# A change to a kernel

A Trainium2 kernel in raw Bass. Each change is traced through the code before it is run; then its result is given, and at the end why.

## The inputs

From the reference program:

~~~python
D_MODEL = 1024
BATCH = 1
SEQ = 512
DEPTH = 2
DEC_BATCH = 8
DEC_SEQ = 1
PAST_LEN = 2048
PAGE_SIZE = 128
N_A_LAYERS = DEPTH // 2
N_B_LAYERS = DEPTH - N_A_LAYERS
H_A = 4
DK_A = D_MODEL // 2 // H_A
DV_A = D_MODEL // H_A
QK_A = H_A * DK_A
VW_A = H_A * DV_A
GATE_RANK = 16
GATE_TAU = 16.0
GLA_CHUNK = 32
IN_A = 2 * QK_A + 2 * VW_A + GATE_RANK
H_B = 8
DH_B = D_MODEL // (2 * H_B)
DV_B = 2 * DH_B
KW_B = H_B * 2 * DH_B
VW_B = H_B * DV_B
Q_BLOCK = 128
N_EXPERTS = 16
N_GROUPS = 4
EXPERTS_PER_GROUP = N_EXPERTS // N_GROUPS
TOP_K = 2
D_FF_EXPERT = D_MODEL // 2
DEEPNORM_ALPHA = (2.0 * DEPTH) ** 0.25
DEEPNORM_BETA = (8.0 * DEPTH) ** -0.25
LN_EPS = 1e-5
RMS_EPS = 1e-6
NEG_BIG = -1e30
kernel_name = 'yoco_gla_diffattn_grouped_moe_step'
~~~

The reference program's inputs, by name, type and shape:

~~~text
x_prompt: float32 [1, 512, 1024]
x_sample: float32 [8, 1, 1024]
c_prompt: float32 [1, 1024]
c_sample: float32 [8, 1024]
state_gla: float32 [1, 8, 4, 128, 256]
cache_k: float32 [160, 128, 8, 128]
cache_v: float32 [160, 128, 8, 128]
page_table: int32 [8, 16]
w_ada: float32 [2, 1024, 6144]
b_ada: float32 [2, 6144]
ln_mix_g: float32 [2, 1024]
ln_mix_b: float32 [2, 1024]
ln_ffn_g: float32 [2, 1024]
ln_ffn_b: float32 [2, 1024]
w_in_a: float32 [1, 1024, 3088]
w_gate_up_a: float32 [1, 16, 512]
b_gate_a: float32 [1, 512]
gn_a: float32 [1, 256]
w_o_a: float32 [1, 1024, 1024]
w_ada_kv: float32 [1024, 2048]
b_ada_kv: float32 [2048]
w_kv: float32 [1024, 2048]
w_q_b: float32 [1, 1024, 1024]
lam_q1: float32 [1, 64]
lam_k1: float32 [1, 64]
lam_q2: float32 [1, 64]
lam_k2: float32 [1, 64]
subln_b: float32 [1, 128]
w_o_b: float32 [1, 1024, 1024]
w_router: float32 [1024, 16]
b_router: float32 [16]
w_exp_gate: float32 [2, 16, 1024, 512]
w_exp_up: float32 [2, 16, 1024, 512]
w_exp_down: float32 [2, 16, 512, 1024]
~~~

## The kernel

This version passes the check below. Parts that the changes do not touch are left out, as marked.

~~~python
import math
from contextlib import ExitStack, nullcontext
import numpy as np
import concourse.bass as bass
from concourse import mybir
F32 = mybir.dt.float32
I32 = mybir.dt.int32
ALU = mybir.AluOpType
ACT = mybir.ActivationFunctionType
AX = mybir.AxisListType
P = 128
D = 1024
KT = D // P
SEQ, NS = 512, 8
TOK = SEQ + NS
TILES = [(i, P) for i in range(SEQ // P)] + [(SEQ // P, NS)]
NTT = len(TILES)
PAST, PAGE = 2048, 128
PAGES = PAST // PAGE
HA, DKA, DVA, CH = 4, 128, 256, 32
HB, DHB, DVB = 8, 64, 128
NE, NG, EPG, FF = 16, 4, 4, 512
DEPTH = 2
ALPHA = (2.0 * DEPTH) ** 0.25
LN_EPS, RMS_EPS, NEG = 1e-5, 1e-6, -1e30
LAM_INIT = 0.8 - 0.6 * math.exp(-0.3 * 1)
# ... lines 27 to 33 stand in the diff
def m_semaphore(nc, name):
    s = nc.alloc_semaphore(name=name)
    held.append(s)
    return nullcontext(s)
def free_semaphores(nc):
    nc.all_engine_barrier()
    nc.clear_and_free_semaphores(list(held))
    held.clear()
    nc.all_engine_barrier()
class Mem:
    pass
def rows_of(ap3, i, n):
    return ap3[0:n, i, :]
def allocate(nc, ctx):
# ... lines 48 to 62 left out
    m.idx = sb("idx", [P, SLOT_TILES], I32)
    m.texp = sb("texp", [1, SLOT_TILES + 1], I32)
    m.full = sb("full", [1, SLOT_TILES], I32)
    m.small = sb("small", [P, 512])
    m.W = sb("arena_w", [P, 24576])
    m.R = sb("arena_r", [P, 9984])
    m.ps = [ctx.enter_context(nc.psum_tensor(f"ps{i}", [P, 512], F32)) for i in range(8)]
    m.psd = lambda n: m.ps[n]
    m.modD = nc.dram_tensor("mod_rows", (NVEC, NS + 1, D), F32).ap()
    m.xmD = nc.dram_tensor("xm_rows", (TOK, D), F32).ap()
# ... lines 73 to 85 left out
def wait(eng, sem, value):
    if not isinstance(value, int) or value > 0:
        eng.wait_ge(sem, value)
# ... lines 89 to 92 left out
def stage_constants(nc, ctx, m):
    s_z = ctx.enter_context(m_semaphore(nc, "const_filled"))
    s_id = ctx.enter_context(m_semaphore(nc, "ident_ok"))
    with nc.Block() as block:
        @block.gpsimd
        def _(g):
# ... lines 99 to 103 left out
            nc.gpsimd.affine_select(out=m.ident[:, :], in_=m.ident[:, :], compare_op=ALU.not_equal, fill=1.0,
                                    base=0, pattern=[[-1, P]], channel_multiplier=1).then_inc(s_id, 1)
# ... lines 106 to 117 left out
def stage_ada(nc, ctx, m, a):
    sem = lambda n: ctx.enter_context(m_semaphore(nc, n))
    c_in, ct_ps, ct_ok = sem("ada_c_in"), sem("ada_ct_ps"), sem("ada_ct_ok")
    w_in = [sem(f"ada_w_in{u}") for u in range(2)]
    b_in = [sem(f"ada_b_in{u}") for u in range(2)]
    mm, ev, copied, summed = (sem(f"ada_{n}") for n in ("mm", "ev", "copied", "summed"))
# ... lines 124 to 135 left out
    with nc.Block() as block:
        @block.sync
        def _(sp):
            sp.dma_start(crow[0:NS, :], a["c_sample"]).then_inc(c_in, 16)
            sp.dma_start(m.R[NS:NS + 1, 0:D], a["c_prompt"]).then_inc(c_in, 16)
            def load(src, i, u, n2):
                sp.dma_start(w[u], pw[src][bass.ds(2 * i + u, 1)].rearrange("a p k n -> p (a k) n")).then_inc(w_in[u], 16)
                sp.dma_start(brow[u], pb[src][bass.ds(2 * i + u, 1)].to_broadcast([NS + 1, D])).then_inc(b_in[u], 16)
            for src, v0, pairs in parts:
# ... lines 145 to 148 left out
                def body(i):
                    for u in range(2):
                        sp.wait_ge(mm, 2 * i + (v0 + u - 1))
                        sp.wait_ge(ev, 2 * i + (v0 + u - 1))
# ... lines 153 to 161 left out
        def _(pe):
# ... lines 163 to 169 left out
            def body(i, v0):
                for u in range(2):
                    pe.wait_ge(w_in[u], 16 * i + 8 * v0 + 16)
                    for n in range(2):
                        last = sample_parts(nc, m, m.ps[n], ct, w[u][:, :, n * 512:(n + 1) * 512])
                    last.then_inc(mm, 1)
                    pe.wait_ge(copied, 2 * i + (v0 + u + 1))
                    if not (v0 == 0 and u == 0 and isinstance(i, int) and i == 0):
                        pe.wait_ge(ev, 2 * i + (v0 + u))
# ... lines 179 to 192 left out
        def _(v):
# ... lines 194 to 197 left out
            def body(i, v0):
                for u in range(2):
# ... lines 200 to 206 left out
                    last.then_inc(ev, 1)
# ... lines 208 to 214 left out
        def _(s):
            def copy(v):
                s.wait_ge(mm, v + 1)
# ... lines 218 to 222 left out
            def store(v, u):
                s.wait_ge(ev, v + 1)
                s.dma_start(m.modD[bass.ds(v, 1)].rearrange("a b n -> (a b) n"), out[u]).then_inc(st[u], 16)
# ... lines 226 to 237 left out
def stage_modulate(nc, ctx, m, name, vec, nvec, have=0, load_x=None, keep_rows=False, ahead=()):
    sem = lambda n: ctx.enter_context(m_semaphore(nc, f"{name}_{n}"))
    mod_in, gate_in, x_in, xm_ok, tr, cp = (sem(n) for n in ("mod_in", "gate_in", "x_in", "xm_ok", "transposed", "copied"))
    rows_out = [sem(f"rows_out{u}") for u in range(2)]
    xm = [m.R[:, u * D:(u + 1) * D] for u in range(2)]
    with nc.Block() as block:
        @block.sync
        def _(sp):
            if not have:
                modulation_rows(sp, m, vec, 0, 2, mod_in)
            if load_x is not None:
                sp.dma_start(m.x[:, 0:NTT - 1, :], load_x[0].rearrange("b (i p) n -> p (b i) n", p=P)).then_inc(x_in, 16)
                sp.dma_start(m.x[0:NS, NTT - 1, :], load_x[1].rearrange("b s n -> (b s) n")).then_inc(x_in, 16)
# ... lines 251 to 263 left out
        def _(v):
            if not have:
                v.wait_ge(mod_in, 32)
            if load_x is not None:
                v.wait_ge(x_in, 32)
# ... lines 269 to 297 left out
def stage_gla_project(nc, ctx, m, a, ahead):
    sem = lambda n: ctx.enter_context(m_semaphore(nc, f"glap_{n}"))
    w_in = [loaded for _, _, loaded in ahead]
# ... lines 301 to 316 left out
    with nc.Block() as block:
        @block.sync
        def _(sp):
            for c in range(6):
                if c >= 2:
# ... lines 322 to 325 left out
                    sp.dma_start(m.wr[c % 2], w_src[:, :, c * 512:(c + 1) * 512]).then_inc(w_in[c % 2], 16)
# ... lines 327 to 332 left out
        def _(pe):
            for c in range(2):
                pe.wait_ge(w_in[c], 16)
# ... lines 336 to 359 left out
            for c in range(4):
                pe.wait_ge(w_in[c % 2], 16 * (c // 2 + 2))
# ... lines 362 to 401 left out
        def _(v):
            v.wait_ge(gd_mm, 1)
            nc.vector.tensor_copy(gd[:, 0:SEQ], m.ps[0][0:16, :])
            nc.vector.tensor_copy(gd[:, SEQ:TOK], m.ps[1][0:16, 0:NS]).then_inc(gd_ev, 1)
# ... lines 406 to 421 left out
def stage_gla_prompt(nc, ctx, m, a):
    sem = lambda n: ctx.enter_context(m_semaphore(nc, f"gla_{n}"))
    fill_ok, tab_ok, zero_ok = sem("fill_ok"), sem("tab_ok"), sem("zero_ok")
    dif_ok, exp_ok, fac_ok, kl_tr, kl_ok, at_mm, at_ok, ds_mm, s_ok, o_mm, o_ev, s_out = (
        sem(n) for n in ("dif_ok", "exp_ok", "fac_ok", "kl_tr", "kl_ok", "at_mm", "at_ok", "ds_mm", "s_ok", "o_mm",
                         "o_ev", "s_out"))
# ... lines 428 to 431 left out
    def take(*shape):
        v = view(m.R, off[0], *shape)
        off[0] += int(np.prod(shape))
        return v
# ... lines 436 to 439 left out
    S = [view(m.W, u * D, HA, DVA) for u in range(2)]
# ... lines 441 to 446 left out
    def odd_even(t):
        pairs = t.rearrange("p h (a b t) -> p h a b t", b=2, t=CH)
        return pairs[:, :, :, 0, :], pairs[:, :, :, 1, :]
    with nc.Block() as block:
        @block.gpsimd
        def _(g):
# ... lines 453 to 456 left out
            nc.gpsimd.affine_select(out=tri, in_=tri, compare_op=ALU.is_ge, fill=0.0, base=0, pattern=[[1, P]],
                                    channel_multiplier=-1).then_inc(tab_ok, 1)
        @block.vector
        def _(v):
            V = nc.vector
            def differences(i):
# ... lines 463 to 480 left out
                V.tensor_tensor(dlast[u], cum[u][:, :, P - 1:P].to_broadcast([P, HA, P]), cum[u], ALU.subtract).then_inc(dif_ok, 1)
            def products(i):
# ... lines 483 to 491 left out
                for n, y in enumerate((k, q)):
                    half = halves(L2[u])[:, :, n, :]
                    V.tensor_tensor(half, halves(y)[:, :, n, :], half, ALU.mult)
                V.tensor_tensor(QE[u], q, QE[u], ALU.mult).then_inc(fac_ok, 1)
            def scores(i):
                v.wait_ge(at_mm, i + 1)
                wait(v, o_mm, i - 1)
                V.tensor_tensor(ats[i % 2], at_ps[i % 2], tri.unsqueeze(1).to_broadcast([P, HA, P]), ALU.mult).then_inc(at_ok, 1)
            def state(i):
                v.wait_ge(ds_mm, i + 1)
                for h in range(HA):
                    new, ds = S[(i + 1) % 2][:, h, :], m.ps[4 + h // 2][:, (h % 2) * DVA:(h % 2 + 1) * DVA]
# ... lines 504 to 614 left out
        def _(sp):
            most = 2 * MIN_PAIRS * P
            sp.dma_start(m.yD[most:SLOTS, :].rearrange("(t p) n -> p t n", p=P),
                         m.lnr[:, 0:1, :].to_broadcast([P, (SLOTS - most) // P, D])).then_inc(y_fill, 16)
# ... lines 619 to 622 left out
def stage_gla_sample(nc, ctx, m, a):
    sem = lambda n: ctx.enter_context(m_semaphore(nc, f"glas_{n}"))
    st_in = [sem(f"st_in{n}") for n in range(NS // 2)]
    eg_ok, sel_ok, dg_ok, vb_mm, s_ok, o_mm, o_out, qs_ok = (sem(n) for n in
# ... lines 627 to 634 left out
    with nc.Block() as block:
# ... lines 636 to 645 left out
        def _(g):
            nc.gpsimd.memset(sel, 0.0).then_inc(sel_ok, 1)
            g.wait_ge(sel_ok, 1)
            nc.gpsimd.affine_select(out=sel.rearrange("r (b n) -> r b n", n=P), in_=sel.rearrange("r (b n) -> r b n", n=P),
                                    compare_op=ALU.not_equal, fill=1.0, base=0, pattern=[[-1, NS], [0, P]],
                                    channel_multiplier=1).then_inc(dg_ok, 1)
# ... lines 652 to 655 left out
        def _(v):
            nc.vector.memset(qsel, 0.0)
            v.drain()
            nc.vector.tensor_copy(qsel[:, :, 0:NS * NS:NS + 1], m.q[:, :, SEQ:TOK]).then_inc(qs_ok, 1)
# ... lines 660 to 695 left out
def stage_mix_output(nc, ctx, m, name, groups, gain, gate_r, factor, w_o, next_vec):
    sem = lambda n: ctx.enter_context(m_semaphore(nc, f"{name}_{n}"))
    gn_in, w_in, eps_ok, sq_ok, sd_ok, row_ok, tr, cp, mm, ev, sh_mm, sh_cp = (sem(n) for n in
# ... lines 699 to 708 left out
    with nc.Block() as block:
        @block.sync
        def _(sp):
            sp.dma_start(gn, gain.partition_broadcast(P)).then_inc(gn_in, 16)
            sp.dma_start(w, w_o.rearrange("(p k) n -> p k n", k=KT)).then_inc(w_in, 16)
# ... lines 714 to 746 left out
        def _(v):
# ... lines 748 to 753 left out
            def squares(n):
# ... lines 755 to 757 left out
                nc.vector.tensor_reduce(out=ss[0:r, i, :], in_=sq[n % 2][0:r, :].rearrange("p (g w) -> p g w", g=groups),
                                        axis=AX.X, op=ALU.add).then_inc(sq_ok, 1)
# ... lines 760 to 773 left out
            for n, (i, r) in enumerate(order):
                v.wait_ge(mm, n + 1)
                banks = (6, 7) if n == 0 else (4, 5) if n % 2 else (6, 7)
                ln.mixed(v, i, r, [m.ps[b] for b in banks]).then_inc(ev, 1)
# ... lines 778 to 782 left out
        def _(pe):
# ... lines 784 to 792 left out
            def project(n):
                i, r = order[n]
                pe.wait_ge(cp, n + 1)
                wait(pe, ev, n - 1)
# ... lines 797 to 800 left out
                last.then_inc(mm, 1)
            transpose(0)
            transpose(1)
            pe.wait_ge(w_in, 16)
# ... lines 805 to 812 left out
            last.then_inc(mm, 1)
# ... lines 814 to 817 left out
class LayerNorm:
    def __init__(self, nc, ctx, m, name):
        sem = lambda n: ctx.enter_context(m_semaphore(nc, f"{name}_ln_{n}"))
# ... lines 821 to 823 left out
        self.tiles = self.sds = self.scales = self.offsets = 0
    def mixed(self, v, i, r, halves):
        nc, m = self.nc, self.m
        for n in range(2):
            c = slice(n * 512, (n + 1) * 512)
# ... lines 829 to 831 left out
    def stats(self, v, i, r):
# ... lines 833 to 841 left out
        self.tiles += 1
        v.wait_ge(self.sd_ok, self.tiles)
# ... lines 844 to 855 left out
        g.wait_ge(self.gained, self.offsets)
        nc.gpsimd.tensor_tensor(m.x[0:r, i, :], m.x[0:r, i, :], m.lnr[0:r, 1, :], ALU.add).then_inc(self.done, 1)
    def scalar(self, s, i, r):
        nc, m = self.nc, self.m
        self.sds += 1
        s.wait_ge(self.var_ok, self.sds)
        nc.scalar.activation(m.rs[0:r, 0, i:i + 1], m.mv[0:r, i, 1:2], ACT.Sqrt, bias=m.small[0:r, 501:502]).then_inc(self.sd_ok, 1)
        s.wait_ge(self.bias_ok, self.sds)
        nc.scalar.activation(m.x[0:r, i, :], m.x[0:r, i, :], ACT.Identity, scale=m.rs[0:r, 0, i:i + 1],
                             bias=m.rs[0:r, 1, i:i + 1]).then_inc(self.scaled, 1)
def expert_weights(nc, ctx, m, l, a):
# ... lines 867 to 883 stand in the diff
        v = view(m.R, off[0], *shape)
        off[0] += int(np.prod(shape))
        return v
    wr, br = take(KT, 32), take(1, NE)[:, 0, :]
    shares = take(1, SEQ + 32)[:, 0, :]
    before = take(NTT + 1, NE)
    L, E, O1, O2, T, RK = (take(NTT, NE) for _ in range(6))
    GS, GM = take(NTT, NG), take(NTT, NG)
    A1, A2, A3 = (take(NTT, 1)[:, :, 0] for _ in range(3))
    G3 = take(NTT, NG)
    valid = take(NTT, 1)[:, :, 0]
    tri = take(1, P)[:, 0, :]
    w16, w4 = take(1, NE)[:, 0, :], take(1, NG)[:, 0, :]
    nt, start, end, zero16 = (take(1, NE)[:, 0, :] for _ in range(4))
# ... lines 898 to 904 stand in the diff
    slot, row = take(2, NTT), take(1, NJ)[:, 0, :]
    reached, token_at, row_hot = take(NJ, SLOT_TILES + 1), take(NJ, SLOT_TILES), take(NJ, P)
    t_e = [P, NTT, NE]
    with nc.Block() as block:
        @block.sync
        def _(sp):
            sp.dma_start(wr[:, :, 0:NE], a["w_router"].rearrange("(p k) n -> p k n", k=KT)).then_inc(w_in, 16)
# ... lines 912 to 919 stand in the diff
            nc.gpsimd.memset(tri, 1.0).then_inc(tri_ok, 1)
            nc.gpsimd.memset(valid, 0.0).then_inc(tri_ok, 1)
            g.wait_ge(tri_ok, 2)
            nc.gpsimd.affine_select(out=tri, in_=tri, compare_op=ALU.is_gt, fill=0.0, base=0, pattern=[[1, P]],
                                    channel_multiplier=-1).then_inc(tab, 1)
            nc.gpsimd.memset(valid[:, 0:NTT - 1], 1.0).then_inc(tab, 1)
# ... lines 926 to 931 stand in the diff
            nc.gpsimd.iota(tile0, pattern=[[P, SLOT_TILES + 1]], base=0, channel_multiplier=0,
                           allow_small_or_imprecise_dtypes=True).then_inc(tab, 1)
            nc.gpsimd.iota(row0, pattern=[[1, P]], base=-P, channel_multiplier=0, allow_small_or_imprecise_dtypes=True).then_inc(tab, 1)
        @block.tensor
        def _(pe):
            pe.wait_ge(w_in, 32)
            pe.wait_ge(wz_ok, 1)
            for k in range(KT):
                g = k % 4
                for bank, t0, n in ((m.ps[0], 0, SEQ), (m.ps[1], SEQ, 32)):
                    last = nc.tensor.matmul(bank[32 * g:32 * g + 32, 0:n], wr[:, k, :], m.xt[:, k, t0:t0 + n],
                                            start=(k < 4), stop=(k >= 4), tile_position=(0, 32 * g))
            last.then_inc(sh_mm, 1)
            pe.wait_ge(sh_cp, 2)
            for i, r in TILES:
                last = nc.tensor.matmul(m.ps[2][0:r, i * NE:(i + 1) * NE], shares[:, i * P:i * P + r], m.fold[:, 0:NE],
# ... lines 948 to 954 stand in the diff
            last = nc.tensor.matmul(m.ps[5][:, 0:NE], m.ones[:, :], before[:, NTT, :], start=True, stop=True)
            last.then_inc(rk_mm, 1)
            for j in range(NJ):
                pe.wait_ge(hot_ok, j + 1)
                last = nc.tensor.matmul(m.ps[4][:, 0:SLOT_TILES], row_hot[:, j, :], token_at[:, j, :],
                                        start=(j == 0), stop=(j == NJ - 1))
            last.then_inc(idx_mm, 1)
        @block.scalar
        def _(s):
            s.wait_ge(sh_mm, 1)
            nc.scalar.copy(shares[:, 0:SEQ], m.ps[0][:, :]).then_inc(sh_cp, 1)
            s.wait_ge(ev, 1)
            nc.scalar.activation(E, L, ACT.Exp).then_inc(ex_ok, 1)
        @block.vector
        def _(v):
            V = nc.vector
            def tt(out, x, y, op):
                last = V.tensor_tensor(out, x, y, op)
                v.drain()
                return last
            def bc(x):
                return x.unsqueeze(2).to_broadcast([P, NTT, x.shape[-1] if False else NE])
            V.memset(wr[:, :, NE:32], 0.0).then_inc(wz_ok, 1)
# ... lines 978 to 981 left out
            v.wait_ge(mm, 1)
            v.wait_ge(w_in, 32)
            v.drain()
            for t0, n, r in ((0, NTT - 1, P), (NTT - 1, 1, NS)):
                V.tensor_tensor(L[0:r, t0:t0 + n, :], m.ps[2][0:r, t0 * NE:(t0 + n) * NE].rearrange("p (i e) -> p i e", e=NE),
                                br[0:r, :].unsqueeze(1).to_broadcast([r, n, NE]), ALU.add)
            v.drain()
            V.tensor_reduce(out=A1, in_=L, axis=AX.X, op=ALU.max)
            v.drain()
            V.tensor_tensor(L, L, bc(A1), ALU.subtract).then_inc(ev, 1)
            v.wait_ge(ex_ok, 1)
            V.tensor_reduce(out=A2, in_=E, axis=AX.X, op=ALU.add)
            v.drain()
            V.reciprocal(A2, A2)
            v.drain()
            tt(E, E, bc(A2), ALU.mult)
            e4 = E.rearrange("p i (g e) -> p i g e", e=EPG)
            pairs = [(x, y) for x in range(EPG) for y in range(x + 1, EPG)]
            for n, (x, y) in enumerate(pairs):
# ... lines 1001 to 1007 stand in the diff
                tt(onehot, score, best.unsqueeze(2).to_broadcast([P, NTT, n]), ALU.is_equal)
                tt(onehot, onehot, weights.unsqueeze(1).to_broadcast([P, NTT, n]), ALU.mult)
                V.tensor_reduce(out=A3, in_=onehot, axis=AX.X, op=ALU.max)
                v.drain()
                tt(onehot, onehot, A3.unsqueeze(2).to_broadcast([P, NTT, n]), ALU.is_equal)
            first_of(GM, GS, A1, w4, NG)
            tt(E.rearrange("p i (g e) -> p i g e", e=EPG), e4, GM.unsqueeze(3).to_broadcast([P, NTT, NG, EPG]), ALU.mult)
            tt(E.rearrange("p i (g e) -> p i g e", e=EPG), e4, GM.unsqueeze(3).to_broadcast([P, NTT, NG, EPG]), ALU.add)
            V.tensor_scalar(E, E, -1.0, None, ALU.add)
            v.drain()
            first_of(O1, E, A1, w16, NE)
            V.scalar_tensor_tensor(out=E, in0=O1, scalar=-4.0, in1=E, op0=ALU.mult, op1=ALU.add)
            v.drain()
            first_of(O2, E, A2, w16, NE)
            tt(A3, A1, A2, ALU.add)
            V.reciprocal(A3, A3)
            v.drain()
            tt(m.wts[:, 0, :], A1, A3, ALU.mult)
            tt(m.wts[:, 1, :], A2, A3, ALU.mult)
            tt(O1, O1, bc(valid), ALU.mult)
            tt(O2, O2, bc(valid), ALU.mult)
            tt(T, O1, O2, ALU.add)
            for i in range(NTT):
# ... lines 1031 to 1039 stand in the diff
            V.memset(zero16, 1.0)
            v.drain()
# ... lines 1042 to 1076 stand in the diff
                v.drain()
                V.tensor_copy(m.dest[:, c, :], slot[:, c, :])
            slot1 = slot.rearrange("p c i -> p (c i)")
            tt(reached, slot1.unsqueeze(2).to_broadcast([P, NJ, SLOT_TILES + 1]),
               tile0.unsqueeze(1).to_broadcast([P, NJ, SLOT_TILES + 1]), ALU.is_ge)
            V.tensor_reduce(out=row, in_=reached, axis=AX.X, op=ALU.add)
            V.tensor_tensor(token_at, reached[:, :, 0:SLOT_TILES], reached[:, :, 1:SLOT_TILES + 1], ALU.subtract)
            tt(tok, tok, valid, ALU.mult)
            V.scalar_tensor_tensor(out=row, in0=row, scalar=float(-P), in1=slot1, op0=ALU.mult, op1=ALU.add)
            by_choice = token_at.rearrange("p (c i) t -> p c i t", i=NTT)
            tt(by_choice, by_choice, tok.unsqueeze(1).unsqueeze(3).to_broadcast([P, 2, NTT, SLOT_TILES]), ALU.mult)
            for j in range(NJ):
                V.tensor_scalar(row_hot[:, j, :], row0, row[:, j:j + 1], None, ALU.is_equal).then_inc(hot_ok, 1)
            v.wait_ge(idx_mm, 1)
            V.tensor_copy(m.idx[:, :], m.ps[4][:, 0:SLOT_TILES])
def stage_experts(nc, ctx, m, l, weights):
    sem = lambda n: ctx.enter_context(m_semaphore(nc, f"moe{l}_{n}"))
    x_in, y_out = ([sem(f"{n}{u}") for u in range(2)] for n in ("x_in", "y_out"))
    x_tr, x_cp, gu_mm, zeroed, e_ok, h_ok, h_tr, h_cp, d_mm, y_v, y_s = (sem(n) for n in
        ("x_tr", "x_cp", "gu_mm", "zeroed", "e_ok", "h_ok", "h_tr", "h_cp", "d_mm", "y_v", "y_s"))
    NT = SLOT_TILES
    FT = FF // P
    wg, wu, wd = (buf for _, buf, _, _, _ in weights)
    wg_in, wu_in, wd_in = (loaded for _, _, _, loaded, _ in weights)
# ... lines 1101 to 1109 left out
    def tiles(eng, step):
        pairs = eng.value_load(m.texp[0:1, NT:NT + 1], min_val=0, max_val=NT // 2 - MIN_PAIRS) + MIN_PAIRS
        for t in range(4):
            step(t // 2, t % 2, t)
        with eng.Fori(2, pairs - 1) as i:
            for u in range(2):
                step(i, u, None)
        step(pairs - 1, 0, None)
        step(pairs - 1, 1, LAST)
        return pairs
    with nc.Block() as block:
# ... lines 1121 to 1136 stand in the diff
                if t is None or t >= 2:
                    g.wait_ge(x_tr, 2 * i + u - 1)
                nc.gpsimd.tensor_copy(ixc[u], m.idx[:, bass.ds(2 * i + u, 1)])
                g.drain()
                g.indirect_dma_start(out=xg[u], out_offset=None, in_=m.xmD,
                                     in_offset=bass.IndirectOffsetOnAxis(ap=ixc[u], axis=0)).then_inc(x_in[u], 16)
            pairs = tiles(g, step)
            for u in range(2):
                g.wait_ge(y_out[u], 16 * pairs)
        @block.tensor
        def _(pe):
            def x_transpose(i, u, first):
                pe.wait_ge(x_in[u], 16 * i + 16)
                if not first:
# ... lines 1151 to 1162 left out
            def both_halves(done, full, product):
                product(0).then_inc(done, 1)
                with pe.If_ne(full.val, 0):
# ... lines 1166 to 1168 left out
            def is_full(tile):
                return pe.value_load(m.full[0:1, tile], min_val=0, max_val=1)
            def down(u, n, wd_value, full):
# ... lines 1172 to 1183 left out
                both_halves(d_mm, full, product)
            def step(i, u, t):
                n = 2 * i + u
                full = is_full(bass.ds(n, 1))
# ... lines 1188 to 1198 left out
                both_halves(gu_mm, full, product)
                if t != 0:
                    full = is_full(bass.ds(n - 1, 1))
# ... lines 1202 to 1208 left out
            pairs = tiles(pe, step)
            full = is_full(bass.ds(2 * pairs - 1, 1))
# ... lines 1211 to 1213 left out
        def _(s):
            def x_copy(u, n):
                s.wait_ge(x_tr, n + 1)
                wait(s, gu_mm, 2 * n - 2)
# ... lines 1218 to 1220 left out
            def h_copy(u, n):
                s.wait_ge(h_tr, n + 1)
                wait(s, d_mm, 2 * n - 2)
                nc.scalar.copy(ht[u], psh[:, :].rearrange("p (k t) -> p k t", t=P)).then_inc(h_cp, 1)
            def y_store(u, n, done):
                s.wait_ge(d_mm, 2 * n + 2)
# ... lines 1227 to 1231 left out
                s.dma_start(m.yD[bass.ds(n * P, P), :], ys[u]).then_inc(y_out[u], 16)
            def step(i, u, t):
                n = 2 * i + u
                s.wait_ge(gu_mm, 2 * n + 2)
# ... lines 1236 to 1246 left out
            pairs = tiles(s, step)
# ... lines 1248 to 1250 left out
        def _(v):
# ... lines 1252 to 1255 left out
            def y_copy(u, n, done):
                v.wait_ge(d_mm, 2 * n + 2)
                wait(v, y_out[u], done)
                V.tensor_copy(ys[u][:, 0:512], psy[0][:, :]).then_inc(y_v, 1)
            def step(i, u, t):
# ... lines 1261 to 1267 left out
            pairs = tiles(v, step)
            y_copy(1, 2 * pairs - 1, 16 * (pairs - 1))
def stage_combine(nc, ctx, m, l, stores=None, next_vec=None):
    sem = lambda n: ctx.enter_context(m_semaphore(nc, f"comb{l}_{n}"))
# ... lines 1272 to 1336 left out
def stage_shared_kv(nc, ctx, m, a, ahead, next_vec):
    sem = lambda n: ctx.enter_context(m_semaphore(nc, f"kv_{n}"))
    w_in = [loaded for _, _, loaded in ahead]
    mm, ev, out, mod_in = sem("mm"), sem("ev"), sem("stored"), sem("next_mod_in")
# ... lines 1341 to 1345 left out
    with nc.Block() as block:
        @block.sync
        def _(sp):
            modulation_rows(sp, m, next_vec, 0, 3, mod_in)
            for c in range(2, 4):
                sp.wait_ge(mm, (NTT - 1) * (c - 1))
                sp.dma_start(m.wr[c % 2], w_src[:, :, c * 512:(c + 1) * 512]).then_inc(w_in[c % 2], 16)
            for j, (t, name) in enumerate(((m.kk, "k"), (m.vv, "v"))):
                sp.wait_ge(ev, 2 * (NTT - 1) * (j + 1))
# ... lines 1355 to 1361 left out
        def _(pe):
            for c in range(4):
                pe.wait_ge(w_in[c % 2], 16 * (c // 2 + 1))
                wait(pe, sh_cp, c)
                sample_parts(nc, m, m.ps[0], m.xt[:, :, SEQ:SEQ + 32], m.wr[c % 2]).then_inc(sh_mm, 1)
                for i in range(NTT - 1):
                    n = c * (NTT - 1) + i
                    wait(pe, ev, n - 3)
# ... lines 1370 to 1372 left out
                    last.then_inc(mm, 1)
# ... lines 1374 to 1386 left out
        def _(v):
            for c in range(4):
                for i in range(NTT - 1):
                    n = c * (NTT - 1) + i
                    v.wait_ge(mm, n + 1)
                    nc.vector.tensor_copy((m.kk, m.vv)[c // 2][:, i, (c % 2) * 512:(c % 2 + 1) * 512],
                                          m.ps[4 + n % 4][:, :]).then_inc(ev, 1)
def stage_queries(nc, ctx, m, a, ahead):
    sem = lambda n: ctx.enter_context(m_semaphore(nc, f"q_{n}"))
    w_in = [loaded for _, _, loaded in ahead]
    mm, ev, smm, sev, qs_out, l_in, l_sum, l_exp, l_row, l_mm, tab0, tab1, tab2, tab3 = (sem(n) for n in
# ... lines 1398 to 1402 left out
    C, CP, GRP, NP = 2 * HB, 32, 4, PAGES + 1
# ... lines 1404 to 1420 left out
    with nc.Block() as block:
        @block.sync
        def _(sp):
            for n, name in enumerate(("lam_q1", "lam_q2", "lam_k1", "lam_k2")):
                sp.dma_start(lrow[:, n * DHB:(n + 1) * DHB], a[name]).then_inc(l_in, 16)
            sp.dma_start(m.pt, a["page_table"].rearrange("b j -> (b j)").unsqueeze(0)).then_inc(pt_in, 16)
# ... lines 1427 to 1431 left out
        def _(g):
            nc.gpsimd.iota(m.dist, pattern=[[1, SEQ]], base=P - SEQ, channel_multiplier=-1,
                           allow_small_or_imprecise_dtypes=True).then_inc(tab0, 1)
            g.wait_ge(tab0, 1)
            nc.gpsimd.affine_select(out=m.dist, in_=m.dist, compare_op=ALU.is_ge, fill=NEG, base=SEQ - P,
                                    pattern=[[-1, SEQ]], channel_multiplier=1).then_inc(tab1, 1)
# ... lines 1438 to 1441 left out
            nc.gpsimd.affine_select(out=odd8, in_=odd8, compare_op=ALU.not_equal, fill=1.0, base=-1,
                                    pattern=[[-2, P // 2]], channel_multiplier=1).then_inc(tab3, 1)
# ... lines 1444 to 1447 left out
            G.iota(nd, pattern=[[P, PAGES]], base=-PAST, channel_multiplier=1, allow_small_or_imprecise_dtypes=True).then_inc(t0, 1)
            G.memset(m.bt[:, PAGES:NP, :], 0.0).then_inc(t0, 1)
            g.wait_ge(t0, 3)
            G.affine_select(out=m.bt[:, PAGES:NP, :], in_=m.bt[:, PAGES:NP, :], compare_op=ALU.is_ge, fill=NEG, base=0,
                            pattern=[[0, 1], [0, C]], channel_multiplier=-1).then_inc(t1, 1)
            for n in range(GRP):
                b3 = m.bmask[n * CP:(n + 1) * CP, :].rearrange("r (h d) -> r h d", d=DVB)
                G.affine_select(out=b3, in_=b3, compare_op=ALU.is_ge, fill=0.0, base=0, pattern=[[-2, HB], [0, DVB]],
                                channel_multiplier=1).then_inc(t1, 1)
                g.wait_ge(t1, 2 * n + 2)
                G.affine_select(out=b3, in_=b3, compare_op=ALU.is_ge, fill=0.0, base=1, pattern=[[2, HB], [0, DVB]],
                                channel_multiplier=-1).then_inc(t1, 1)
                g.wait_ge(t1, 2 * n + 3)
        @block.tensor
        def _(pe):
            for c in range(2):
                pe.wait_ge(w_in[c], 16)
                for j in range(4):
                    n = 4 * c + j
                    wait(pe, ev, n - 1)
# ... lines 1468 to 1470 left out
                    last.then_inc(mm, 1)
# ... lines 1472 to 1478 left out
        def _(s):
            for n in range(HB):
                s.wait_ge(mm, n + 1)
                nc.scalar.activation(m.qt[:, n, :], m.ps[n % 2][:, :], ACT.Copy, scale=DHB ** -0.5).then_inc(ev, 1)
# ... lines 1483 to 1489 left out
        def _(v):
# ... lines 1491 to 1501 left out
            nc.vector.tensor_reduce(out=lsum, in_=lprod.rearrange("p (a b) -> p a b", b=DHB), axis=AX.X, op=ALU.add).then_inc(l_sum, 1)
# ... lines 1503 to 1516 left out
def stage_attention(nc, ctx, m, a):
    sem = lambda n: ctx.enter_context(m_semaphore(nc, f"at_{n}"))
# ... lines 1519 to 1531 left out
    C, CP = 2 * HB, 32
    NP = PAGES + 1
    base = 4608
# ... lines 1535 to 1571 left out
    with nc.Block() as block:
        @block.sync
        def _(sp):
            def load_values(b, p):
# ... lines 1576 to 1585 left out
                for g, page in enumerate(pages):
# ... lines 1587 to 1591 left out
                    sp.dma_start(buf, vs[bass.ds(page, 1)].rearrange("g p n -> p (g n)")).then_inc(loaded, 16)
                if p == (6 if last_seq else 2):
                    sp.dma_start(vn[0:1, :], m.newD[1][bass.ds(b, 1), :]).then_inc(vn_in, 16)
            LAG = 5
            def body(b):
                first = isinstance(b, int) and b == 0
                for j in range(PAGES):
# ... lines 1599 to 1603 left out
                    if j == (0 if first else RING - 1):
                        sp.dma_start(qb, m.qsD[bass.ds(b, 1), :].to_broadcast([P, D])).then_inc(q_in, 16)
                        if first:
                            sp.wait_ge(z_ok, 2)
                        sp.dma_start(kn[0:1, :], m.newD[0][bass.ds(b, 1), :]).then_inc(kn_in, 16)
                    sp.dma_start(kp[j % RING], ks[bass.ds(page, 1)].rearrange("g p n -> p (g n)")).then_inc(k_in[j % RING], 16)
# ... lines 1610 to 1631 left out
        def _(pe):
# ... lines 1633 to 1650 left out
            def values(b, p):
                half = p % 2
# ... lines 1653 to 1660 left out
                elif isinstance(b, int) and b == NS - 1 and p >= 2:
                    pe.wait_ge(v_in[half], 32 * (VG // 2 * b + 2))
                else:
                    pe.wait_ge(v_in[half], 32 * (VG // 2 * b + p // 2 + 1))
# ... lines 1665 to 1723 left out
        def _(s):
            def stage(h):
                wait(s, k_tr, h)
                nc.scalar.copy(khr, m.kk[:, 0:NQ, bass.ds(h * P, P)]).then_inc(kr_ok, 1)
# ... lines 1728 to 1737 left out
            def row_out(b):
# ... lines 1739 to 1744 left out
                s.dma_start(m.osD[bass.ds(b, 1), :], orow).then_inc(o_out, 16)
# ... lines 1746 to 1775 left out
        def _(v):
# ... lines 1777 to 1810 left out
            def sum_page(b, j):
# ... lines 1812 to 1818 left out
                V.tensor_reduce(out=S[:, j, :], in_=prod.rearrange("p (c d) -> p c d", d=DHB),
                                axis=AX.X, op=ALU.add).then_inc(ks_ok, 1)
# ... lines 1821 to 1827 left out
            def body(b):
# ... lines 1829 to 1849 left out
                V.tensor_reduce(out=m1, in_=S.rearrange("p j c -> p c j"), axis=AX.X, op=ALU.max).then_inc(mx_ok, 1)
# ... lines 1851 to 1857 left out
                V.tensor_tensor(S, S, MISC[:, P:P + C].unsqueeze(1).to_broadcast([P, NP, C]), ALU.subtract).then_inc(sh_ok, 1)
# ... lines 1859 to 1863 left out
                V.tensor_copy(lw[:, :, 0:C], lsum.unsqueeze(1).to_broadcast([P, GRP, C])).then_inc(l_ok, 1)
# ... lines 1865 to 1878 left out
def build(nc, a):
    held.clear()
    with ExitStack() as ctx:
# ... lines 1882 to 1892 left out
        weights = expert_weights(nc, ctx, m, 0, a)
# ... lines 1894 to 1908 left out
        weights = expert_weights(nc, ctx, m, 1, a)
# ... lines 1910 to 1928 left out
~~~

## The check

Each version is built for the chip and then run in the instruction-level simulator with its race detector on. The run must end, and the outputs must be finite and agree with the reference within bounds. A version can fail by a data race, a semaphore race, a deadlock, NaN or inf, wrong values, a read of memory that it has not written, or a refusal by the build. The simulator fills memory that was never written with NaN and refuses most reads of bytes that still belong to an earlier tile.

## Change 1, to the kernel above

~~~diff
--- before.py
+++ after.py
@@ -27,7 +27,8 @@
 TAU = 16.0
 SLOT_TILES = (2 * TOK + NE * (P - 1)) // P
 SLOTS = SLOT_TILES * P
-MIN_PAIRS = (-(-2 * TOK // P) + 1) // 2
+MORE = SLOT_TILES - NE
+MIN_PAIRS = NE // 2
 LAST = SLOT_TILES + 1
 NVEC = 6 * DEPTH + 2
 held = []
@@ -867,17 +868,15 @@
     return [(n, [view(m.W, (2 * j + u) * 4096, k, 4096 // k) for u in range(2)], a[f"w_exp_{n}"][l],
              [ctx.enter_context(m_semaphore(nc, f"moe{l}_{n}_in{u}")) for u in range(2)], k)
             for j, (n, k) in enumerate((("gate", KT), ("up", KT), ("down", FF // P)))]
-def load_expert(sp, m, weights, tile, u, free=None):
-    e = sp.value_load(m.texp[0:1, tile], min_val=0, max_val=NE - 1)
+def load_expert(sp, m, weights, tile, u):
+    e = tile if isinstance(tile, int) else sp.value_load(m.texp[0:1, tile], min_val=0, max_val=NE - 1)
     for name, buf, source, loaded, k in weights:
-        if free is not None:
-            sp.wait_ge(*free[name])
         sp.dma_start(buf[u].rearrange("p k n -> p (k n)"),
                      source[bass.ds(e, 1)].rearrange("a (p k) n -> p (a k n)", k=k)).then_inc(loaded[u], 16)
 def stage_route(nc, ctx, m, l, a, weights):
     sem = lambda n: ctx.enter_context(m_semaphore(nc, f"route{l}_{n}"))
-    w_in, ln_in, tab, mm, ev, sel_ok, rk_mm, hot_ok, idx_mm, tri_ok, te_ok = (sem(n) for n in
-        ("w_in", "ln_in", "tab", "mm", "ev", "sel_ok", "rk_mm", "hot_ok", "idx_mm", "tri_ok", "te_ok"))
+    w_in, ln_in, tab, mm, ev, sel_ok, rk_mm, hot_ok, idx_mm, tri_ok = (sem(n) for n in
+        ("w_in", "ln_in", "tab", "mm", "ev", "sel_ok", "rk_mm", "hot_ok", "idx_mm", "tri_ok"))
     ex_ok, wz_ok, sh_mm, sh_cp = (sem(n) for n in ("ex_ok", "wz_ok", "sh_mm", "sh_cp"))
     off = [2 * D]
     def take(*shape):
@@ -898,7 +897,8 @@
     tmp16 = take(1, NE)[:, 0, :]
     lim = take(1, NE)[:, 0, :]
     cmp_ = take(SLOT_TILES, NE)
-    cmp2 = take(SLOT_TILES, NE)
+    cmp2 = take(MORE, NE)
+    first, far = take(1, NE)[:, 0, :], take(NTT, NE)
     tix, tef = take(1, SLOT_TILES)[:, 0, :], take(1, SLOT_TILES)[:, 0, :]
     NJ = 2 * NTT
     tok, tile0, row0 = take(1, NTT)[:, 0, :], take(1, SLOT_TILES + 1)[:, 0, :], take(1, P)[:, 0, :]
@@ -912,8 +912,8 @@
             sp.dma_start(br, a["b_router"].partition_broadcast(P)).then_inc(w_in, 16)
             sp.dma_start(m.lnr[:, 0, :], a["ln_ffn_g"][l].partition_broadcast(P)).then_inc(ln_in, 16)
             sp.dma_start(m.lnr[:, 1, :], a["ln_ffn_b"][l].partition_broadcast(P)).then_inc(ln_in, 16)
-            sp.wait_ge(te_ok, 1)
-            load_expert(sp, m, weights[0:2], slice(0, 1), 0)
+            load_expert(sp, m, weights, 0, 0)
+            load_expert(sp, m, weights[0:2], 1, 1)
             sp.wait_ge(ln_in, 32)
         @block.gpsimd
         def _(g):
@@ -926,6 +926,7 @@
             nc.gpsimd.memset(valid[0:NS, NTT - 1:NTT], 1.0).then_inc(tab, 1)
             nc.gpsimd.iota(w16, pattern=[[-1, NE]], base=NE, channel_multiplier=0, allow_small_or_imprecise_dtypes=True).then_inc(tab, 1)
             nc.gpsimd.iota(w4, pattern=[[-1, NG]], base=NG, channel_multiplier=0, allow_small_or_imprecise_dtypes=True).then_inc(tab, 1)
+            nc.gpsimd.iota(first, pattern=[[P, NE]], base=0, channel_multiplier=0, allow_small_or_imprecise_dtypes=True).then_inc(tab, 1)
             nc.gpsimd.iota(tix, pattern=[[1, SLOT_TILES]], base=0, channel_multiplier=0,
                            allow_small_or_imprecise_dtypes=True).then_inc(tab, 1)
             nc.gpsimd.iota(tok, pattern=[[P, NTT]], base=0, channel_multiplier=1, allow_small_or_imprecise_dtypes=True).then_inc(tab, 1)
@@ -948,7 +949,7 @@
                                         start=True, stop=True)
             last.then_inc(mm, 1)
             pe.wait_ge(sel_ok, 1)
-            pe.wait_ge(tab, 9)
+            pe.wait_ge(tab, 10)
             nc.tensor.matmul(m.ps[3][:, 0:NTT * NE], m.ones[:, :], before[:, 0:NTT, :].rearrange("p i e -> p (i e)"),
                              start=True, stop=False)
             nc.tensor.matmul(m.ps[3][:, 0:NTT * NE], tri, T.rearrange("p i e -> p (i e)"), start=False, stop=True)
@@ -1001,7 +1002,7 @@
                 tt(G3 if n else GS, e4[:, :, :, x], e4[:, :, :, y], ALU.add)
                 if n:
                     tt(GS, GS, G3, ALU.max)
-            v.wait_ge(tab, 9)
+            v.wait_ge(tab, 10)
             def first_of(onehot, score, best, weights, n):
                 V.tensor_reduce(out=best, in_=score, axis=AX.X, op=ALU.max)
                 v.drain()
@@ -1031,9 +1032,9 @@
                 tt(before[:, i + 1, :], before[:, i, :], T[:, i, :], ALU.add)
             v.nop().then_inc(sel_ok, 1)
             v.wait_ge(rk_mm, 1)
-            V.tensor_scalar(nt, m.ps[5][:, 0:NE], 0.0, None, ALU.is_gt)
-            v.drain()
-            for c in range(1, NTT):
+            V.tensor_scalar(nt, m.ps[5][:, 0:NE], float(P), None, ALU.is_gt)
+            v.drain()
+            for c in range(2, NTT):
                 V.tensor_scalar(tmp16, m.ps[5][:, 0:NE], float(c * P), None, ALU.is_gt)
                 v.drain()
                 tt(nt, nt, tmp16, ALU.add)
@@ -1042,35 +1043,38 @@
             V.tensor_tensor_scan(end, zero16, nt, 0.0, ALU.mult, ALU.add)
             v.drain()
             tt(start, end, nt, ALU.subtract)
-            V.tensor_scalar(start, start, float(P), None, ALU.mult)
-            v.drain()
+            V.tensor_scalar(far, m.ps[3][:, 0:NTT * NE].rearrange("p (i e) -> p i e", e=NE), float(P), None, ALU.is_ge)
+            V.scalar_tensor_tensor(out=lim, in0=start, scalar=float(P), in1=first, op0=ALU.mult, op1=ALU.subtract)
+            v.drain()
+            V.tensor_scalar(lim, lim, float((NE - 1) * P), None, ALU.add)
             V.tensor_tensor(RK, m.ps[3][:, 0:NTT * NE].rearrange("p (i e) -> p i e", e=NE),
-                            start.unsqueeze(1).to_broadcast([P, NTT, NE]), ALU.add)
-            v.drain()
-            tt(cmp_, end.unsqueeze(1).to_broadcast([P, SLOT_TILES, NE]), tix.unsqueeze(2).to_broadcast([P, SLOT_TILES, NE]), ALU.is_le)
-            V.tensor_reduce(out=tef, in_=cmp_, axis=AX.X, op=ALU.add)
-            v.drain()
-            V.tensor_scalar(tef, tef, float(NE - 1), None, ALU.min)
-            v.drain()
-            V.tensor_copy(m.texp[0:1, 0:SLOT_TILES], tef[0:1, :])
-            V.tensor_tensor(lim, start, m.ps[5][:, 0:NE], ALU.add)
-            v.drain()
-            V.tensor_scalar(start, start, 1.0 / P, None, ALU.mult)
-            V.tensor_scalar(lim, lim, 1.0 / P, -0.5, ALU.mult, ALU.add)
-            v.drain()
-            tt(cmp_, start.unsqueeze(1).to_broadcast([P, SLOT_TILES, NE]), tix.unsqueeze(2).to_broadcast([P, SLOT_TILES, NE]), ALU.is_le)
-            tt(cmp2, lim.unsqueeze(1).to_broadcast([P, SLOT_TILES, NE]), tix.unsqueeze(2).to_broadcast([P, SLOT_TILES, NE]), ALU.is_gt)
-            tt(cmp_, cmp_, cmp2, ALU.mult)
-            V.tensor_reduce(out=tef, in_=cmp_, axis=AX.X, op=ALU.add)
-            v.drain()
-            V.tensor_copy(m.full[0:1, :], tef[0:1, :])
-            v.drain()
-            half = SLOT_TILES // 2
-            V.tensor_scalar(tef[0:1, 0:half], tix[0:1, 0:SLOT_TILES:2], end[0:1, NE - 1:NE], None, ALU.is_lt)
+                            first.unsqueeze(1).to_broadcast([P, NTT, NE]), ALU.add)
+            v.drain()
+            tt(far, far, lim.unsqueeze(1).to_broadcast([P, NTT, NE]), ALU.mult)
+            tt(RK, RK, far, ALU.add)
+            one = cmp_[0:1, 0:MORE, :]
+            tt(one, end[0:1].unsqueeze(1).to_broadcast([1, MORE, NE]), tix[0:1, 0:MORE].unsqueeze(2).to_broadcast([1, MORE, NE]), ALU.is_le)
+            V.tensor_copy(m.texp[0:1, 0:NE], tix[0:1, 0:NE])
+            V.tensor_reduce(out=tef[0:1, 0:MORE], in_=one, axis=AX.X, op=ALU.add)
+            v.drain()
+            V.tensor_scalar(m.texp[0:1, NE:SLOT_TILES], tef[0:1, 0:MORE], float(NE - 1), None, ALU.min)
+            V.scalar_tensor_tensor(out=lim[0:1], in0=m.ps[5][0:1, 0:NE], scalar=1.0 / P, in1=start[0:1], op0=ALU.mult, op1=ALU.add)
+            v.drain()
+            V.tensor_scalar(lim[0:1], lim[0:1], -1.5, None, ALU.add)
+            v.drain()
+            tt(one, start[0:1].unsqueeze(1).to_broadcast([1, MORE, NE]), tix[0:1, 0:MORE].unsqueeze(2).to_broadcast([1, MORE, NE]), ALU.is_le)
+            tt(cmp2[0:1], lim[0:1].unsqueeze(1).to_broadcast([1, MORE, NE]), tix[0:1, 0:MORE].unsqueeze(2).to_broadcast([1, MORE, NE]), ALU.is_gt)
+            tt(one, one, cmp2[0:1], ALU.mult)
+            V.tensor_reduce(out=tef[0:1, 0:MORE], in_=one, axis=AX.X, op=ALU.add)
+            V.tensor_scalar(m.full[0:1, 0:NE], m.ps[5][0:1, 0:NE], float(P // 2), None, ALU.is_gt)
+            v.drain()
+            V.tensor_copy(m.full[0:1, NE:SLOT_TILES], tef[0:1, 0:MORE])
+            half = MORE // 2
+            V.tensor_scalar(tef[0:1, 0:half], tix[0:1, 0:MORE:2], end[0:1, NE - 1:NE], None, ALU.is_lt)
             v.drain()
             V.tensor_reduce(out=tmp16[0:1, 0:1], in_=tef[0:1, 0:half], axis=AX.X, op=ALU.add)
             v.drain()
-            V.tensor_scalar(m.texp[0:1, SLOT_TILES:SLOT_TILES + 1], tmp16[0:1, 0:1], float(-MIN_PAIRS), None, ALU.add).then_inc(te_ok, 1)
+            V.tensor_copy(m.texp[0:1, SLOT_TILES:SLOT_TILES + 1], tmp16[0:1, 0:1])
             for c, O in enumerate((O1, O2)):
                 tt(O, O, RK, ALU.mult)
                 V.tensor_reduce(out=slot[:, c, :], in_=O, axis=AX.X, op=ALU.add)
@@ -1121,16 +1125,16 @@
         @block.sync
         def _(sp):
             def step(i, u, t):
-                if t == 0:
-                    sp.wait_ge(x_in[0], 16)
-                    load_expert(sp, m, weights[2:3], slice(0, 1), 0)
-                elif t == 1:
-                    load_expert(sp, m, weights, slice(1, 2), 1)
-                else:
-                    load_expert(sp, m, weights, bass.ds(2 * i + u, 1), u,
-                                {"gate": (gu_mm, 4 * i + (2 * u - 2)), "up": (gu_mm, 4 * i + (2 * u - 2)),
-                                 "down": (d_mm, 4 * i + (2 * u - 2))})
-            tiles(sp, step)
+                if t == 0 or t == 1:
+                    return
+                n = 2 * i + u
+                sp.wait_ge(gu_mm, 2 * n - 2)
+                load_expert(sp, m, weights[0:2], bass.ds(n, 1), u)
+                wait(sp, d_mm, 2 * n - 4)
+                load_expert(sp, m, weights[2:3], bass.ds(n - 1, 1), 1 - u)
+            pairs = tiles(sp, step)
+            sp.wait_ge(d_mm, 4 * pairs - 4)
+            load_expert(sp, m, weights[2:3], bass.ds(2 * pairs - 1, 1), 1)
         @block.gpsimd
         def _(g):
             def step(i, u, t):
~~~

### Trace

1. Hunks in order.
 - Constants: `MORE = SLOT_TILES - NE` is new, and `MIN_PAIRS` becomes `NE // 2`.
 - `load_expert`: `free` goes, and an integer tile is accepted.
 - `te_ok` goes.
 - `cmp2` shrinks; `first` and `far` are added in `m.R`.
 - Route sync queue: tile 0's three weights and tile 1's gate and up are loaded with no wait.
 - One more `iota`; `tab` waits go from 9 to 10 on two engines.
 - Vector arithmetic for `nt`, `lim`, `RK`, `texp` and `full` is rewritten; it reads banks 3 and 5.
 - Experts sync queue: the waits on `gu_mm` and `d_mm` move from `load_expert` into the step; down weights load one tile later.

2. Constants. TOK = 520, so SLOT_TILES = (1040 + 2032) // 128 = 24 and MORE = 8. MIN_PAIRS goes from 5 to 8. Extra tiles total the sum of ceil(c/128) - 1 over the experts that have rows. Each needs 129 rows of its expert, so 1040 rows give at most 8. The layout fits, and pairs are 8 to 12. `value_load` has max 24//2 - 8 = 4, and `texp[24]` counts those of 0, 2, 4, 6 below the extra total, at most 4.

3. Space in `m.R`. `cmp2` falls from 384 to 128 words; `first` and `far` add 16 + 80. The sum shrinks by 160 words, so every later take still fits in 9984.

4. `tab` count. Increments: tri, valid, valid[0:NS], w16, w4, first, tix, tok, tile0, row0. That is 10. The vector engine waits for 10 before `first_of`, which precedes every read of `first` and `tix`. Ten is also the maximum, so neither wait can be met early.

5. `nt`. Thresholds are 128, then c = 2, 3, 4: 256, 384, 512. A count of 520 gives 4 extras (5 tiles); a count of 128 gives 0; 129 gives 1. The scan gives `end` and `start` in extra-tile units.

6. Slots. `RK = rank + first` with first = 128e. For rank >= 128, `far*lim` adds 128*start - 128e + 1920, giving rank + 128*start + 1920. At rank 128, start 0, this is 2048, the first row of tile 16. Ranks come from strict `tri` (`is_gt`), so they start at 0. All values are small integers and exact in fp32. `far`, `lim` and `first` cover all 128 partitions.

7. Drains in that part. `far` and `lim` are written, then `v.drain()`. `lim` is scaled in place and `RK` written, then `v.drain()`. `tt(far...)` and `tt(RK...)` each drain. Every value read was written before a drain.

8. `texp`. Entries 0..15 are copied from `tix`, the expert numbers themselves. `one[t,e] = end[e] <= t` sums to the expert owning extra tile t; unused tiles give 16, cut to 15. `tef` is drained before the write into `texp[16:24]`. The int32 output from `tensor_scalar` was already used for `texp[24]`.

9. `full`. For extra tile t, rows are c - 128(1 + t - start). More than 64 rows means c/128 + start - 1.5 > t, which is `lim`. Past `end`, c/128 - 1.5 > ceil(c/128) - 1 is false; with c = 0 it is false too. For first tiles, c > 64 is the test, since a count above 128 also fills more than half. The `scalar_tensor_tensor` has one PSUM input, bank 5, and `start` in SBUF, so the limit of one PSUM tensor input on VectorE holds. The -1.5 step has drains on both sides.

10. The pair count. `V.tensor_copy(m.full[0:1, NE:SLOT_TILES], tef[0:1, 0:MORE])` is followed directly by `V.tensor_scalar(tef[0:1, 0:half], ...)`. A drain stood between such lines before. Is this a fault? It is a write after a read on one engine, not a read after a write. The Trainium skill's VectorE page calls the stale case a same-engine read-after-write; its TensorE page calls the DVE queue strict FIFO. The copy's 8 reads begin ahead of the next instruction, whose writes come only after its own passage through the pipeline. The values stay right. Whether the race detector charges such a pair is shown by no printed line, so some risk remains. The following reduce and copy are each drained.

11. Route loads. Down u=0 lies at W words 16384..20479, gate u=1 at 4096..8191, up u=1 at 12288..16383. Printed route scratch is all in `m.R` from 2*D. Is anything else live in W? The allocations in lines 48 to 62 and the stage order are left out. The old code wrote gate and up of u=0 in this same block, behind `te_ok`. No printed line reads W in route, and no conflict can be shown.

12. Removed waits. `te_ok` guarded the `texp` read; route now uses integers 0 and 1, which match entries 0 and 1. All later reads of `texp` are in the experts block, as before for `full`. `x_in[0] >= 16` guarded no buffer: the gather goes to `xg`, not to W, and nothing had read the down buffer of this layer.

13. Experts sync. `gu_mm` and `d_mm` rise by 2 per tile.
 - n=2: `gu_mm >= 2` (tile 0 done), gate/up tile 2 into u=0; the `d_mm` wait is 0 and skipped; down tile 1 goes into u=1, first use.
 - n=3: `gu_mm >= 4`, then `d_mm >= 2`, and down tile 2 into u=0 after tile 0's down.
 - Middle, n=9: `gu_mm >= 16` is tile 7 done; `d_mm >= 14` is tile 6 done; down tile 8 goes into u=0, last used by tile 6.
 - pairs=8: the last step n=15 loads down 14 into u=0. Then `d_mm >= 28` is tile 13 done, and down 15 goes into u=1.
 Each tile is loaded once per weight, so the `loaded[u]` totals per buffer match the former ones.

14. Cycle? TensorE runs gate/up n, then down n-1. The sync queue needs gate/up n-2 and down n-3 before it loads gate/up n, down n-1. Both are earlier in TensorE's order, so no cycle forms. Each reload of a buffer follows a matmul that had waited for the previous load, so one semaphore never has two loads in flight.

15. `y_fill`: most = 2048, filling rows 2048..3071 with 8 broadcast tiles. Tiles 0..15 are always computed because pairs >= 8, so no row of `yD` is left unwritten. Empty expert tiles have index 0 and gather token 0, finite data.

16. Weighing. Slot arithmetic, `tab`, full flags and the weight waits all close. The riskiest new access is down tile n-1 into buffer 1-u, closed by `wait(sp, d_mm, 2 * n - 4)`. The residue is the undrained reuse of `tef` and the unseen use of W. The forecast is a pass, with a data race as the main alternative.

Verdict before the run: it passes the check (chance of passing: 75 in 100).

### Result

The version failed with a data race.

~~~text
RaceCondition: Single-core race (core 0)
WRITE(arena_r) without proper synchronization with prior op READ(arena_r) which is DVE instruction #382, but this WRITE is only synchronized with DVE instructions through #381.
Prior Instruction I-2497 : DVE TensorCopy out=[dt.int32@full_set+16:[[24, 1], [1, 8]]] in=[dt.float32@arena_r_set+4396:[[9984, 1], [1, 8]]] 
Current Instruction I-2498 : DVE TensorScalarPtr out=[dt.float32@arena_r_set+4396:[[9984, 1], [1, 4]]] in=[dt.float32@arena_r_set+4372:[[9984, 1], [2, 4]], dt.float32@arena_r_set+3715:[[9984, 1], [1, 1]]] op0=AluOpType.is_lt reverse0=False op1=AluOpType.bypass reverse1=False apply_transpose=False is_tensor_scalar_addr=False is_scalar_tensor_tensor=False is_tensor_tensor_scan=False negate_second_output=False 
~~~

## Trying a fix

Step 10 found this. I-2497, DVE #382, is the copy into `m.full` reading eight `tef` words at `arena_r` 4396; I-2498 rewrites four of them, synchronized only through #381. A drain must separate them. The other printed reuses of `tef`, `lim` and `one` are drained.

~~~diff
--- before.py
+++ after.py
@@ -1070,4 +1070,5 @@
             v.drain()
             V.tensor_copy(m.full[0:1, NE:SLOT_TILES], tef[0:1, 0:MORE])
+            v.drain()
             half = MORE // 2
             V.tensor_scalar(tef[0:1, 0:half], tix[0:1, 0:MORE:2], end[0:1, NE - 1:NE], None, ALU.is_lt)
~~~

The drain makes the copy's read of `tef` complete before the pair count overwrites those words. It changes no value, semaphore count or space total. The remaining risk is a fault hidden behind this one: the early weight loads into `m.W`, whose other uses are partly left out, or the experts queue, which this run had not yet shown clean. The printed waits there close, so a pass is likely. Chance of passing: 84 in 100.

The patched version passed the check.

The run confirms that the drain closes the reported pair and that no further fault shows in this check; nothing was run on a chip. It cures the fault and keeps all of the change. "A drain must separate them" is too strong: writing the comparison to other free words of `tef`, and reducing from them, would also remove the conflict. The printed lines show no second place to mend.

## Why change 1 failed

The deciding rule comes from the race detector's message: a DVE write over words that an earlier DVE instruction reads must be synchronized past that read. Before the change, the copy into `m.full` and the pair count's write to `tef` had a `v.drain()` between them, and the change dropped it.

Chip (not run): the Trainium skill's VectorE page measures stale data for a same-engine read-after-write. It also says that a next op that is not held starts earlier. Damage from this write-after-read looks unlikely, but no run here settles it.

The trace in hindsight. Step 10 found the exact pair and the missing drain, then closed it with "It is a write after a read on one engine, not a read after a write" and "The values stay right."

It assumed that queue order plus pipeline delay orders the earlier read. FIFO gives issue order, and a measurement of stale reads says nothing of the opposite hazard. The check also fails on an unordered pair even when the values come out right. The step left the detector's view as "some risk", and the last step then forecast a pass.

The printed code pointed the other way. The removed lines had `v.drain()` at this very place. The helper `tt` drains after every operation, and the new `lim` code has a drain between the `far` product that reads `lim` and the later overwrite of `lim[0:1]`.

The other counts hold on recount: ten `tab` increments, 160 words saved, at most eight extra tiles, and the `gu_mm` and `d_mm` thresholds. Step 2 reaches the bound of eight by a loose reason, that each extra tile needs 129 rows. An expert with k extra tiles needs at least 128k + 1 rows, and since 9 * 128 is 1152, more than 1040, the bound still holds. Step 7 says that `lim` is scaled in place; the line adds `float((NE - 1) * P)` to it, which leaves that step's account of the drains as it is.

To carry over. When a rewrite of a raw Vector sequence drops or moves a `v.drain()`, or adds a write, list for each write the earlier reads of the same words that no drain or semaphore wait has ordered before it. Under this race detector such an unordered overlap is a fault even where both instructions are on one engine.
